# Splitting the second half of the mix/down accumulator into two tiles, reusing them as raw-weight and sum buffers, and loading the first block of x on two queues

A Trainium2 kernel in Tile, reviewed for correctness before it was run.

## The reference

~~~python
import math
import jax, jax.numpy as jnp
from jax import lax
import numpy as np
D_MODEL = 2048
BATCH = 1
SEQ = 256
DEPTH = 1
SSM_HEAD_DIM = 64
SSM_HEADS = D_MODEL // SSM_HEAD_DIM
D_SSM = SSM_HEADS * SSM_HEAD_DIM
SSM_GROUPS = 8
HEADS_PER_GROUP = SSM_HEADS // SSM_GROUPS
D_STATE = 128
CONV_WIDTH = 4
SSD_CHUNK = 128
D_XBC = D_SSM + 2 * SSM_GROUPS * D_STATE
ATT_HEAD_DIM = 128
ATT_HEADS = D_MODEL // ATT_HEAD_DIM
D_ATT = ATT_HEADS * ATT_HEAD_DIM
DILATION_PAIRS = ((128, 1), (512, 4), (2048, 16))
ATT_BLOCK = 128
D_MIX = D_SSM + D_ATT
IN_SPLITS = (D_SSM,
             D_SSM + D_XBC,
             D_SSM + D_XBC + SSM_HEADS,
             D_SSM + D_XBC + SSM_HEADS + D_ATT,
             D_SSM + D_XBC + SSM_HEADS + 2 * D_ATT)
D_IN_PROJ = D_SSM + D_XBC + SSM_HEADS + 3 * D_ATT
D_FF = 4 * D_MODEL
EPS = 1e-6
kernel_name = "hymba_ssd_dilated_swa_sqrelu"
def rmsnorm(x, w):
    xf = x.astype(jnp.float32)
    xf = xf * lax.rsqrt(jnp.mean(xf * xf, axis=-1, keepdims=True) + EPS)
    return (xf * w.astype(jnp.float32)).astype(x.dtype)
def causal_depthwise_conv(u, w, b):
    out = lax.conv_general_dilated(
        u, w[:, None, :].astype(u.dtype), window_strides=(1,),
        padding=[(CONV_WIDTH - 1, 0)],
        dimension_numbers=('NWC', 'WIO', 'NWC'),
        feature_group_count=u.shape[-1])
    return out + b.astype(u.dtype)
def ssd_chunked(xh, dt, a, bm, cm):
    b_, s_ = xh.shape[:2]
    nc = s_ // SSD_CHUNK
    def chunk(t):
        return t.reshape((b_, nc, SSD_CHUNK) + t.shape[2:])
    xc, dtc, bc, cc = chunk(xh), chunk(dt), chunk(bm), chunk(cm)
    a_cs = jnp.cumsum(dtc * a, axis=2).transpose(0, 1, 3, 4, 2)
    causal = jnp.tril(jnp.ones((SSD_CHUNK, SSD_CHUNK), dtype=bool))
    decay_in = jnp.exp(jnp.where(causal, a_cs[..., :, None] - a_cs[..., None, :], -jnp.inf))
    cb = jnp.einsum('bcign,bcjgn->bcgij', cc, bc)
    xdt = xc * dtc[..., None]
    y_diag = jnp.einsum('bcgrij,bcjgrp->bcigrp', cb[:, :, :, None] * decay_in, xdt)
    decay_to_end = jnp.exp(a_cs[..., -1:] - a_cs)
    states = jnp.einsum('bcjgn,bcgrj,bcjgrp->bcgrpn', bc, decay_to_end, xdt)
    chunk_decay = jnp.exp(a_cs[..., -1])
    def step(h, inp):
        st, dec = inp
        return h * dec[..., None, None] + st, h
    h0 = jnp.zeros(states.shape[:1] + states.shape[2:], jnp.float32)
    _, prev = lax.scan(step, h0, (jnp.swapaxes(states, 0, 1), jnp.swapaxes(chunk_decay, 0, 1)))
    prev = jnp.swapaxes(prev, 0, 1)
    y_off = jnp.einsum('bcign,bcgrpn,bcgri->bcigrp', cc, prev, jnp.exp(a_cs))
    return (y_diag + y_off).reshape(xh.shape)
def dilated_window_attention(q, k, v, window, dilation):
    b_, s_, h_, d_ = q.shape
    sd = s_ // dilation
    reach = window // dilation
    nb = -(-sd // ATT_BLOCK)
    lp = nb * ATT_BLOCK
    bd = b_ * dilation
    def decimate(t):
        t = t.reshape(b_, sd, dilation, h_, d_).transpose(0, 2, 1, 3, 4)
        t = t.reshape(bd, sd, h_, d_)
        return jnp.pad(t, ((0, 0), (0, lp - sd), (0, 0), (0, 0)))
    def with_prev(t):
        t = jnp.pad(t, ((0, 0), (ATT_BLOCK, 0), (0, 0), (0, 0)))
        t = t.reshape(bd, nb + 1, ATT_BLOCK, h_, d_)
        return jnp.concatenate([t[:, :-1], t[:, 1:]], axis=2)
    qb = decimate(q).reshape(bd, nb, ATT_BLOCK, h_, d_)
    kb = with_prev(decimate(k))
    vb = with_prev(decimate(v))
    s = jnp.einsum('bnqhd,bnkhd->bnhqk', qb, kb)
    qi = jnp.arange(ATT_BLOCK)[:, None]
    kj = jnp.arange(2 * ATT_BLOCK)[None, :]
    dist = ATT_BLOCK + qi - kj
    key_pos = (jnp.arange(nb)[:, None, None] - 1) * ATT_BLOCK + kj[None]
    mask = (dist >= 0) & (dist <= reach) & (key_pos >= 0)
    s = jnp.where(mask[None, :, None], s, -jnp.inf)
    m = jnp.max(s, axis=-1, keepdims=True)
    p = jnp.exp(s - m)
    den = jnp.sum(p, axis=-1)
    o = jnp.einsum('bnhqk,bnkhd->bnqhd', p, vb) / jnp.swapaxes(den, 2, 3)[..., None]
    lse = jnp.swapaxes(m[..., 0] + jnp.log(den), 2, 3)
    def undecimate(t):
        t = t.reshape((bd, lp) + t.shape[3:])[:, :sd]
        t = t.reshape((b_, dilation, sd) + t.shape[2:])
        return jnp.moveaxis(t, 1, 2).reshape((b_, s_) + t.shape[3:])
    return undecimate(o), undecimate(lse)
def hybrid_mixer(u, w_in, conv_w, conv_b, dt_bias, a_log, d_skip, ssm_norm_w, w_out):
    b_, s_, _ = u.shape
    f32 = jnp.float32
    proj = jnp.einsum('bsd,de->bse', u, w_in)
    z, xbc, dt_raw, q, k, v = jnp.split(proj, IN_SPLITS, axis=-1)
    xbc = jax.nn.silu(causal_depthwise_conv(xbc, conv_w, conv_b))
    xs, bm, cm = jnp.split(xbc, (D_SSM, D_SSM + SSM_GROUPS * D_STATE), axis=-1)
    xh = xs.astype(f32).reshape(b_, s_, SSM_GROUPS, HEADS_PER_GROUP, SSM_HEAD_DIM)
    dt = jax.nn.softplus(dt_raw.astype(f32) + dt_bias.astype(f32))
    dt = dt.reshape(b_, s_, SSM_GROUPS, HEADS_PER_GROUP)
    a = -jnp.exp(a_log.astype(f32)).reshape(SSM_GROUPS, HEADS_PER_GROUP)
    bm = bm.astype(f32).reshape(b_, s_, SSM_GROUPS, D_STATE)
    cm = cm.astype(f32).reshape(b_, s_, SSM_GROUPS, D_STATE)
    y = ssd_chunked(xh, dt, a, bm, cm)
    y = y + d_skip.astype(f32).reshape(SSM_GROUPS, HEADS_PER_GROUP)[:, :, None] * xh
    yg = y.reshape(b_, s_, SSM_GROUPS, -1) * jax.nn.silu(z.astype(f32)).reshape(b_, s_, SSM_GROUPS, -1)
    yg = yg * lax.rsqrt(jnp.mean(yg * yg, axis=-1, keepdims=True) + EPS)
    y_ssm = (yg.reshape(b_, s_, D_SSM) * ssm_norm_w.astype(f32)).astype(u.dtype)
    qh = q.astype(f32).reshape(b_, s_, ATT_HEADS, ATT_HEAD_DIM) * (ATT_HEAD_DIM ** -0.5)
    kh = k.astype(f32).reshape(b_, s_, ATT_HEADS, ATT_HEAD_DIM)
    vh = v.astype(f32).reshape(b_, s_, ATT_HEADS, ATT_HEAD_DIM)
    outs, lses = [], []
    for window, dilation in DILATION_PAIRS:
        o, l = dilated_window_attention(qh, kh, vh, window, dilation)
        outs.append(o)
        lses.append(l)
    wts = jax.nn.softmax(jnp.stack(lses, axis=0), axis=0)
    y_att = jnp.einsum('ibsh,ibshd->bshd', wts, jnp.stack(outs, axis=0))
    y_att = y_att.reshape(b_, s_, D_ATT).astype(u.dtype)
    y_mix = jnp.concatenate([y_ssm, y_att], axis=-1)
    return jnp.einsum('bse,ed->bsd', y_mix, w_out)
def squared_relu_mlp(u, w_up, w_down):
    hdn = jax.nn.relu(jnp.einsum('bsd,df->bsf', u, w_up))
    return jnp.einsum('bsf,fd->bsd', hdn * hdn, w_down)
def setup_inputs(seed: int = 0) -> dict:
    key = jax.random.key(seed)
    ks = jax.random.split(key, 16)
    L = DEPTH
    def gain(k, n):
        return 1.0 + 0.1 * jax.random.normal(k, (L, n), jnp.float32)
    dt0 = jnp.exp(jax.random.uniform(ks[5], (L, SSM_HEADS), jnp.float32,
                                     math.log(1e-3), math.log(1e-1)))
    dt_bias = dt0 + jnp.log(-jnp.expm1(-dt0))
    return {
        "x": jax.random.normal(ks[0], (BATCH, SEQ, D_MODEL), jnp.float32),
        "norm_mix_pre": gain(ks[1], D_MODEL),
        "w_in": jax.random.normal(ks[2], (L, D_MODEL, D_IN_PROJ), jnp.float32) * D_MODEL ** -0.5,
        "conv_w": jax.random.normal(ks[3], (L, CONV_WIDTH, D_XBC), jnp.float32) * CONV_WIDTH ** -0.5,
        "conv_b": 0.01 * jax.random.normal(ks[4], (L, D_XBC), jnp.float32),
        "dt_bias": dt_bias,
        "a_log": jnp.log(jax.random.uniform(ks[6], (L, SSM_HEADS), jnp.float32, 1.0, 16.0)),
        "d_skip": gain(ks[7], SSM_HEADS),
        "ssm_norm_w": gain(ks[8], D_SSM),
        "w_out": jax.random.normal(ks[9], (L, D_MIX, D_MODEL), jnp.float32) * D_MIX ** -0.5,
        "norm_mix_post": gain(ks[10], D_MODEL),
        "norm_mlp_pre": gain(ks[11], D_MODEL),
        "w_up": jax.random.normal(ks[12], (L, D_MODEL, D_FF), jnp.float32) * D_MODEL ** -0.5,
        "w_down": jax.random.normal(ks[13], (L, D_FF, D_MODEL), jnp.float32) * D_FF ** -0.5,
        "norm_mlp_post": gain(ks[14], D_MODEL),
    }
def reference(x, norm_mix_pre, w_in, conv_w, conv_b, dt_bias, a_log, d_skip, ssm_norm_w,
              w_out, norm_mix_post, norm_mlp_pre, w_up, w_down, norm_mlp_post):
    h = x
    for i in range(DEPTH):
        mix = hybrid_mixer(rmsnorm(h, norm_mix_pre[i]), w_in[i], conv_w[i], conv_b[i],
                           dt_bias[i], a_log[i], d_skip[i], ssm_norm_w[i], w_out[i])
        h = h + rmsnorm(mix, norm_mix_post[i])
        ff = squared_relu_mlp(rmsnorm(h, norm_mlp_pre[i]), w_up[i], w_down[i])
        h = h + rmsnorm(ff, norm_mlp_post[i])
    return h
_drawn_inputs = setup_inputs
def setup_inputs(seed=0):
    import zlib
    import numpy as np
    out = dict(_drawn_inputs(seed))
    spreads = {}
    factors = {'conv_b': 5.587}
    for name, (base, spread) in spreads.items():
        noise = np.random.default_rng([zlib.crc32(name.encode()), seed]).standard_normal(out[name].shape)
        drawn = base * np.exp(spread * noise) if base else spread * noise
        out[name] = __import__('jax').numpy.asarray(drawn.astype(out[name].dtype))
    for name, factor in factors.items():
        out[name] = (out[name] * factor).astype(out[name].dtype)
    return out
~~~

## The kernel before

This version passed the check below.

Parts that the change does not touch are left out, as marked.

~~~python
from collections import deque
from contextlib import ExitStack, contextmanager
import numpy as np
import concourse.bass as bass
import concourse.tile as tile
from concourse import mybir
from concourse._compat import with_exitstack
F32 = mybir.dt.float32
F32R = mybir.dt.float32r
BF16 = mybir.dt.bfloat16
AF = mybir.ActivationFunctionType
ALU = mybir.AluOpType
P = 128
S = 256
D = 2048
NT = S // P
NK = D // P
DSSM = 2048
NG = 8
HPG = 4
HD = 64
NST = 128
NH = 16
DH = 128
DFF = 8192
EPS = 1e-6
COL_Z = 0
COL_X = DSSM
COL_B = COL_X + DSSM
COL_C = COL_B + NG * NST
COL_DT = COL_C + NG * NST
COL_Q = COL_DT + 32
COL_K = COL_Q + NH * DH
COL_V = COL_K + NH * DH
NB = 512
KB = 2
EARLY = 5
MASKED = -1.0e30
PAIRS = ((128, 1), (512, 4), (2048, 16))
AHEAD = 1_000_000
BUFS = 5
RAWS = 4
LAG_DOWN = 3
WARM = 6
STAY = 4
SUMS = 10
FINE = 6
FIRST = 3
UP_SEVENS = (1, 3, 4, 6)
V_SEVENS = (1, 3, 5, 6)
QK_SEVENS = (1, 3, 5)
PAIRS_AHEAD = 4
# ... lines 53 to 67 left out
def hymba_layer(ctx: ExitStack, tc: tile.TileContext, x, norm_mix_pre, w_in, conv_w, conv_b, dt_bias, a_log,
# ... lines 69 to 71 left out
    w_in, w_out, w_up, w_down = w_in[0], w_out[0], w_up[0], w_down[0]
    xt = x[0].rearrange("(t p) d -> p t d", p=P)
    ot = out[0].rearrange("(t p) d -> p t d", p=P)
    cp = ctx.enter_context(tc.tile_pool(name="cp", bufs=1))
    edge = ctx.enter_context(tc.tile_pool(name="edge", bufs=1, side="right"))
    edge.tile([P, 120], F32, name="edge_r")
    wp = ctx.enter_context(tc.tile_pool(name="wp", bufs=1))
    big = ctx.enter_context(tc.tile_pool(name="big", bufs=1))
    pacc = ctx.enter_context(tc.tile_pool(name="pacc", bufs=6, space=bass.MemoryType.PSUM))
    psm = ctx.enter_context(tc.tile_pool(name="psm", bufs=2, space=bass.MemoryType.PSUM))
    dram = ctx.enter_context(tc.tile_pool(name="dram", bufs=1, space=bass.MemoryType.DRAM))
    us = []
    def new_u():
        a, b, c = (big.tile([P, n, 2, S], F32R, name=name)
# ... lines 86 to 91 left out
    sh = big.tile([P, NK, S], F32R, name="sh")
    sl = big.tile([P, NK, S], F32R, name="sl")
    att = {}
    def part(k):
        return (sh, sl, k) if k < NK else (att["h"], att["l"], k - NK)
    mid = ExitStack()
    fp = mid.enter_context(tc.tile_pool(name="fp", bufs=1))
    ident = cp.tile([P, P], F32, name="ident")
    cst = fp.tile([P, consts.shape[1] - P], F32, name="cst")
# ... lines 101 to 104 left out
    ones = cp.tile([P, P], F32, name="ones")
    half = cp.tile([P, 16], F32, name="half")
    cp.tile([P, 80], F32, name="edge_l")
    def bank():
        return pacc.tile([P, NB], F32, name="acc")
    def psmall():
        return psm.tile([P, NB], F32, name="ps")
    def rsqrt_mean(dst, sums, n):
        m = cp.tile(list(sums.shape), F32, name="rm", bufs=2)
        nc.vector.tensor_scalar(m, sums, 1.0 / n, EPS, op0=ALU.mult, op1=ALU.add)
        nc.gpsimd.tensor_tensor(dst, m, half[:, :sums.shape[1]], op=ALU.pow)
    def split(hi, lo, src, scale=None):
        if scale is None:
# ... lines 118 to 121 left out
    def fetch(src, k0, c0, step=KB, into=None, pair=None):
        raw = wp.tile([P, KB, NB], F32, name="raw", bufs=RAWS) if into is None else into
        if pair is not None:
            nc.sync.dma_start(raw[:, 0], pair)
            loaded[:] = [nc.sync.dma_start(raw[:, 1], src[(k0 + 1) * P:(k0 + 2) * P, c0:c0 + NB])]
            return raw
        for j in range(0, KB, step):
            rs = slice((k0 + j) * P, (k0 + j + step) * P)
            loaded[:] = [nc.sync.dma_start(raw[:, j:j + step], src[rs, c0:c0 + NB].rearrange("(k p) n -> p k n", p=P))]
        return raw
    loaded = []
    def tmp():
# ... lines 134 to 136 left out
        return hp.tile([P, NB], F32, name="r", bufs=4)
    def sum_tile():
        return room["sum"] if "own" in room else hp.tile([P, KB, NB], F32, name="e")
    room = {}
    def in_place_of_u():
        a, b = big.tile([P, SUMS, 2, S], F32R, name="ua"), big.tile([P, KB, 2, S], F32R, name="ub")
        room["sums"] = [a[:, k] for k in range(SUMS)] + [b[:, k] for k in range(KB)]
        c = big.tile([P, NK - SUMS - KB, NB], F32, name="uc")
        room["raw"] = [c[:, k:k + KB] for k in range(0, NK - SUMS - KB, KB)]
        room["turn"] = -RAWS
        room["acts"] = part
        sums_of.clear()
    def tiles_of(t, columns):
        return [t[:, :, c0:c0 + NB] for c0 in columns]
    def beside_up(raws, turn):
        room["sums"] = [v[:, k:k + KB] for k in range(NK // 2, NK, KB) for v in (ah, al)]
        b = hp.tile([P, NT, NB], F32, name="hb")
        room["shared"] = [[b[:, t] for t in range(NT)],
                          [hp.tile([P, NB], F32, name="wpost", bufs=2) for _ in range(NT)]]
        room["raw"], room["turn"], room["acts"], room["chain"] = raws, turn, act_u, True
        sums_of.clear()
    def beside_down():
        a = hp.tile([P, 3 * KB, 2, S], F32R, name="ha")
        b = hp.tile([P, KB, 2, S], F32R, name="hb")
        room["sums"] = [a[:, k] for k in range(3 * KB)] + [b[:, k] for k in range(KB)]
        room["sums"] += [hp.tile([P, 2, S], F32R, name="wpost", bufs=2) for _ in range(2)]
        room["raw"], room["turn"], room["acts"] = [*tiles_of(mws[1], (0, NB))], 0, part
        sums_of.clear()
    def fetch_next(src, k0, c0, pair=None):
        turn = room["turn"]
        room["turn"] += 1
        n = turn % (RAWS + len(room["raw"])) - RAWS
        into = None if turn < 0 or n < 0 else room["raw"][n]
        with ExitStack() as order:
            for last in loaded if room.get("chain") else ():
                order.enter_context(tc.issue_after(last.ins))
            return fetch(src, k0, c0, into=into, pair=pair)
    def parts():
        return [wp.tile([P, KB, NB], F32R, name=n, bufs=BUFS) for n in ("hi", "lo")]
# ... lines 176 to 181 left out
    def in_line():
        with ExitStack() as order:
            for last in line.values():
                order.enter_context(tc.issue_after(last.ins))
            yield
    def split_in_line(hi, lo, raw):
        with in_line():
            line["act"], line["dve"] = split(hi, lo, raw)
    def add_in_line(dst, a, b, op=ALU.add):
        with in_line():
# ... lines 192 to 212 left out
    places = [dram.tile([P, NB], F32, name=f"pair{i}") for i in range(PAIRS_AHEAD + 1)]
# ... lines 214 to 220 left out
    def weights(src, k0, c0, fetch=fetch):
        with tc.high_priority(offset=AHEAD):
            raw = fetch(src, k0, c0)
            hi, lo = parts()
            if fetch is fetch_next:
                split_in_line(hi, lo, raw)
                return hi, lo
            line.clear()
            with ExitStack() as order:
                while behind:
                    order.enter_context(tc.issue_after(behind.pop().ins))
                split(hi, lo, raw)
        return hi, lo
    waiting = deque()
# ... lines 235 to 240 left out
    def drain():
        while waiting:
            pump()
    def row_tile(dst, t, parts, k0, acts, begin, end):
        hi, lo = parts
        ts = slice(t * P, (t + 1) * P)
        for j in range(KB):
            a_h, a_l, r = acts(k0 * KB + j)
            nc.tensor.matmul(dst, a_h[:, r, ts], hi[:, j], start=begin and j == 0, stop=False)
            nc.tensor.matmul(dst, a_h[:, r, ts], lo[:, j], start=False, stop=False)
            product[t] = nc.tensor.matmul(dst, a_l[:, r, ts], hi[:, j], start=False, stop=end and j == KB - 1)
    def row_tiles(src, c0, ks, acc, acts, first=True, last=True, lag=0, at_end=None, pumps=1, fetch=fetch):
        held = {}
        n = len(ks)
        for i in range(n + lag):
            if i < n:
                held[i] = weights(src, ks[i] * KB, c0, fetch)
            for t, at in ((0, i), (1, i - lag)):
                if not 0 <= at < n:
                    continue
                row_tile(acc[t], t, held[at], ks[at], acts, first and at == 0, last and at == n - 1)
                if at == n - 1 and at_end:
                    at_end(t, acc[t])
            pump(pumps)
    def gemm_tokens(src, c0, acts, nk, lag=0, at_end=None, pumps=1):
        acc = [bank() for _ in range(NT)]
        row_tiles(src, c0, range(nk // KB), acc, acts, True, True, lag, at_end, pumps)
        return acc
    sums_of = {}
    def sums_of_acts(k):
        if k in sums_of:
            return sums_of[k]
        places = room["sums"][2 * len(sums_of):][:2]
        h_, l_, r = room["acts"](k * KB)
        with tc.high_priority(offset=AHEAD):
            a, c = (tmp().rearrange("p (i s) -> p i s", s=P) for _ in range(2))
# ... lines 277 to 285 left out
    def seven(src, ca, cb, k, acc, more, first, last):
        ch, cl = sums_of_acts(k)
        h_, l_, r = room["acts"](k * KB)
        with tc.high_priority(offset=AHEAD):
            raw_a = fetch_next(src, k * KB, ca)
# ... lines 291 to 309 left out
        for dst, (a_h, a_l), (hi, lo), j, own in (
# ... lines 311 to 316 left out
            nc.tensor.matmul(dst, a_l, hi[:, j], start=False, stop=own and last)
    def combine_new(dst, more):
        with tc.high_priority(offset=AHEAD):
            a, b = dst
# ... lines 321 to 338 left out
    def unit(src, n, order, last, acc, more, combine, lag=0, at_end=(None, None), first=True, ending=None,
             ready=None):
        cols = n if isinstance(n, tuple) else (n * NB, (n + 1) * NB)
        sevens = [k for k, by_seven in order if by_seven]
        for i, (k, by_seven) in enumerate(order):
            if i + 1 < len(order) and order[i + 1][1]:
                sums_of_acts(order[i + 1][0])
# ... lines 346 to 351 left out
            else:
                for b in range(2):
                    row_tiles(src, cols[b], [k], acc[b::2], room["acts"], first and i == 0, False,
                              fetch=fetch_next)
            if k == sevens[-1]:
                combine(more)
        for b in range(2):
            if b and ending:
                ended.append(ending(cols[b], last, acc))
            else:
                row_tiles(src, cols[b], last, acc[b::2], room["acts"], False, True, lag if b else 0, at_end[b],
                          fetch=fetch_last if b else fetch_next)
    def features():
# ... lines 365 to 381 left out
    def added(dst, acc):
        with tc.high_priority(offset=AHEAD):
            for f, a in enumerate(acc):
                nc.scalar.activation(dst[:, f], a[:, 1], AF.Copy)
                nc.vector.tensor_tensor(dst[:, f], a[:, 0], dst[:, f], op=ALU.add)
# ... lines 387 to 389 left out
    sq1 = cp.tile([P, NT, 4], F32, name="sq1")
    rstd = cp.tile([P, NT], F32, name="rstd")
    par = cp.tile([P, P], F32, name="par")
    cw = fp.tile([P, 4, 32], F32, name="cw")
    bias_b = fp.tile([P, 32], F32, name="bias_b")
    a_b = fp.tile([P, 32], F32, name="a_b")
    skip_b = fp.tile([P, 32], F32, name="skip_b")
# ... lines 397 to 400 left out
    xp = xp_.enter_context(tc.tile_pool(name="xp", bufs=1, side="right", reuse_waits="tile"))
    xs0 = xp.tile([P, NT, D], F32, name="xs0")
    pre = xp.tile([16, P], F32, name="pre")
    rows = xp.tile([64, P], F32, name="rows")
    crow = xp.tile([P, P], F32, name="crow")
    def warm(n):
        p = psmall()
        for _ in range(n):
            nc.tensor.matmul(p[:, 0:P], ones, ones, start=True, stop=True)
    def load_x(k0):
        cs = slice(k0 * P, (k0 + KB) * P)
        nc.sync.dma_start(xs0[:, :, cs], xt[:, :, cs])
    def load_parameters():
        for r, src in enumerate((norm_mlp_pre, ssm_norm_w)):
            nc.sync.dma_start(rows[16 * r:16 * r + 16], src[0].rearrange("(k p) -> k p", p=P))
        nc.sync.dma_start(rows[32:64], conv_b[0].rearrange("(k p) -> k p", p=P))
        nc.sync.dma_start(crow, conv_w[0].rearrange("w (k p) -> (w k) p", p=P))
        nc.sync.dma_start(cst, consts[:, P:])
        for dst, src in ((bias_b, dt_bias), (a_b, a_log), (skip_b, d_skip)):
            nc.sync.dma_start(dst, src[0].partition_broadcast(P))
    def turn_parameters():
        q = psmall()
# ... lines 423 to 427 left out
    def turn_x(k0):
        q = [psmall() for _ in range(KB)] if k0 % (2 * KB) else spare
        for f in range(KB):
            for t in range(NT):
                ks = slice((k0 + f) * P, (k0 + f + 1) * P)
                nc.tensor.transpose(q[f][:, t * P:(t + 1) * P], xs0[:, t, ks], ident)
        return q
    def split_x(k0, q, f):
        return split(u(k0 + f)[:, 0], u(k0 + f)[:, 1], q[f][:, :S], w_pre[:, k0 + f:k0 + f + 1])
    def squares(i):
        c, t = divmod(i, NT)
        junk = xp.tile([P, NB], BF16, name="junk", bufs=2)
        nc.scalar.activation(junk, xs0[:, t, c * NB:(c + 1) * NB], AF.Square, accum_out=sq1[:, t, c:c + 1])
    def first_block():
        acc = features()
        raws = {}
        def load(k0):
            raws[k0] = fetch(w_in, k0, COL_B, step=1 if k0 < FINE else KB)
        def part(k0, hi, lo, js):
            split(hi[:, js], lo[:, js], raws[k0][:, js])
        load_x(0)
        load(0)
        load_x(KB)
        load(KB)
        p = psmall()
        nc.tensor.transpose(p[:, 0:16], pre, ident[0:16, 0:16])
        nc.vector.tensor_copy(w_pre, p[:, 0:16])
        q = turn_x(0)
        warm(STAY)
        hi, lo = parts()
        for f in range(KB):
            split_x(0, q, f)
            part(0, hi, lo, slice(f, f + 1))
        for k0 in range(0, NK, KB):
            k1, k2 = k0 + KB, k0 + 2 * KB
            if k2 < NK:
                load_x(k2)
                load(k2)
            elif k2 == NK:
# ... lines 467 to 474 left out
            if k1 >= FINE:
                part(k1, hi, lo, slice(0, KB))
            for f in range(KB):
                behind[:] = split_x(k1, q, f)
                if k1 < FINE:
                    part(k1, hi, lo, slice(f, f + 1))
            if k0 >= 4:
                squares(k0 // KB - 2)
        return acc
    nc.scalar.activation(rstd, half[:, 0:NT], AF.Copy)
    with tc.high_priority(offset=2 * AHEAD), tc.manual_schedule():
        nc.sync.dma_start(ident, consts[:, 0:P])
        nc.scalar.dma_start(pre, norm_mix_pre[0].rearrange("(k p) -> k p", p=P))
        warm(WARM)
        first = first_block()
    turn_parameters()
    for i in (5, 6, 7):
        squares(i)
    xp_.close()
    sq = cp.tile([P, NT], F32, name="sq")
    nc.vector.tensor_reduce(sq, sq1, axis=mybir.AxisListType.X, op=ALU.add)
    rsqrt_mean(rstd, sq, D)
    def over_partitions(dst, col):
        p = psmall()
        for t in range(NT):
            dg = cp.tile([P, P], F32, name="dg", bufs=2)
# ... lines 501 to 503 left out
    rbc = cp.tile([P, S], F32, name="rbc")
    rbq = fp.tile([P, S], F32, name="rbq")
    mp = mid.enter_context(tc.tile_pool(name="mp", bufs=1))
    ssd = ExitStack()
    sp1 = ssd.enter_context(tc.tile_pool(name="sp1", bufs=1, side="right", reuse_waits="tile"))
    dt = fp.tile([P, NT, 32], F32, name="dt")
    dA = fp.tile([P, NT, 32], F32, name="dA")
    acs = fp.tile([P, NT, 32], F32, name="acs")
    eacs = fp.tile([P, 32], F32, name="eacs")
    toend = fp.tile([P, 32], F32, name="toend")
    acs_d = dram.tile([32, S], F32, name="acs_d")
    def steps():
        raw = sp1.tile([P, NK, 32], F32, name="raw_dt")
        nc.scalar.dma_start(raw, w_in[:, COL_DT:COL_DT + 32].rearrange("(k p) n -> p k n", p=P))
        wdt = sp1.tile([P, NK, 64], F32R, name="wdt")
        split(wdt[:, :, 0:32], wdt[:, :, 32:64], raw)
        yield
        yield
# ... lines 522 to 525 left out
        both = sp1.tile([64, S], F32, name="both")
# ... lines 527 to 531 left out
        y = sp1.tile([P, NT, 32], F32, name="dt_y")
# ... lines 533 to 535 left out
        e = sp1.tile([P, NT, 32], F32, name="dt_e")
        nc.vector.scalar_tensor_tensor(e, y, -1.0, y, op0=ALU.mult, op1=ALU.min)
        nc.scalar.activation(e, e, AF.Exp)
        r = sp1.tile([P, NT, 32], F32, name="dt_r")
        nc.vector.tensor_scalar(r, e, 2.0, None, op0=ALU.add)
        nc.vector.reciprocal(r, r)
        s = sp1.tile([P, NT, 32], F32, name="dt_s")
        nc.vector.tensor_mul(s, e, r)
        q = sp1.tile([P, NT, 32], F32, name="dt_q")
        nc.vector.tensor_mul(q, s, s)
        h = sp1.tile([P, NT, 32], F32, name="dt_h")
# ... lines 547 to 549 left out
        nc.vector.scalar_tensor_tensor(h, h, 2.0, s, op0=ALU.add, op1=ALU.mult)
        nc.vector.scalar_tensor_tensor(dt, y, 0.0, h, op0=ALU.max, op1=ALU.add)
        ea = sp1.tile([P, 32], F32, name="dt_a")
        nc.scalar.activation(ea, a_b, AF.Exp)
        yield
        for t in range(NT):
            nc.vector.scalar_tensor_tensor(dA[:, t], dt[:, t], -1.0, ea, op0=ALU.mult, op1=ALU.mult)
        yield
        yield
# ... lines 559 to 569 left out
        rowed = sp1.tile([32, S], F32, name="rowed")
        nc.vector.tensor_copy(rowed, p[:32, :S])
        nc.scalar.dma_start(acs_d, rowed)
    def conv_block(c0, ft0, acc=None):
        first = acc
        acc = acc or gemm_features(w_in, c0)
        dst = mp.tile([P, 4, S], F32, name="cT", bufs=5)
# ... lines 577 to 589 left out
    def conv(dst, ft0):
        for b in range(2):
            pad = sp1.tile([P, 2, S + 3], F32, name="pad", bufs=2)
# ... lines 593 to 603 left out
    def gate_block(c0):
        acc = gemm_tokens(w_in, c0, act_u, NK)
        dst = mp.tile([P, NT, NB], F32, name="tk", bufs=3)
# ... lines 607 to 609 left out
    def ssd_group(sp, g, bT, cT, xT, z):
        hs = slice(HPG * g, HPG * (g + 1))
        bc = sp.tile([P, HPG, S], F32, name="bc")
# ... lines 613 to 618 left out
        cbm = sp.tile([P, NT, P], F32, name="cbm")
        nc.vector.tensor_tensor(cbm, p[:, :S].rearrange("p (c i) -> p c i", c=NT),
                                triu[:, None, :].to_broadcast([P, NT, P]), op=ALU.mult)
        bn = sp.tile([P, P], F32, name="bn")
# ... lines 623 to 627 left out
        xs = sp.tile([P, NT, HPG, HD], F32, name="xs")
        nc.scalar.activation(xs.rearrange("p c r d -> p c (r d)"), p, AF.Copy)
        xdt = sp.tile([P, NT, HPG, HD], F32, name="xdt")
        for c in range(NT):
            nc.vector.tensor_tensor(xdt[:, c], xs[:, c], dt[:, c, hs, None].to_broadcast([P, HPG, HD]), op=ALU.mult)
        xdd = sp.tile([P, HPG, HD], F32, name="xdd")
        nc.gpsimd.tensor_tensor(xdd, xdt[:, 0], toend[:, hs, None].to_broadcast([P, HPG, HD]), op=ALU.mult)
# ... lines 635 to 646 left out
        st = sp.tile([P, HPG * HD], F32, name="st")
# ... lines 648 to 650 left out
        yo = sp.tile([P, HPG, HD], F32, name="yo")
# ... lines 652 to 658 left out
        yg = sp.tile([P, NT, HPG * HD], F32, name="yg")
# ... lines 660 to 662 left out
        gs = sp.tile([P, NT], F32, name="gs")
        for c in range(NT):
            junk = sp.tile([P, HPG * HD], BF16, name="gj")
            nc.scalar.activation(junk, yg[:, c], AF.Square, accum_out=gs[:, c:c + 1])
        gr = sp.tile([P, NT], F32, name="gr")
# ... lines 668 to 680 left out
    sp = ssd.enter_context(tc.tile_pool(name="sp", bufs=2, side="right", reuse_waits="tile"))
# ... lines 682 to 693 left out
    def attention(ap, h, qT, kT, v):
# ... lines 695 to 702 left out
        for j, s in enumerate(pair):
            sm = ap.tile([P, 3 * P], F32, name="sm", bufs=4)
            mx = ap.tile([P, 2], F32, name="mx", bufs=4)
            den = ap.tile([P, 2], F32, name="den", bufs=4)
            for t, (cs, mk) in enumerate(spans):
                nc.vector.tensor_tensor_reduce(sm[:, cs], s[:, cs], mk, op0=ALU.add, op1=ALU.min, scale=-1.0,
                                               scalar=3.0e38, accum_out=mx[:, t:t + 1])
                nc.scalar.activation(sm[:, cs], sm[:, cs], AF.Exp, bias=mx[:, t:t + 1], scale=-1.0,
                                     accum_out=den[:, t:t + 1])
            nc.vector.reciprocal(den, den)
            for t, (cs, mk) in enumerate(spans):
                nc.vector.tensor_scalar(sm[:, cs], sm[:, cs], den[:, t:t + 1], None, op0=ALU.mult)
            pair[j] = sm
# ... lines 716 to 723 left out
        for j, p in enumerate(turned):
            pair[j] = ap.tile([P, 3 * P], F32, name="pT", bufs=4)
# ... lines 726 to 733 left out
    def queries(c0, scale, pumps=(1,)):
        acc = gemm_features(w_in, c0, pumps=pumps)
        dst = mp.tile([P, 4, S], F32, name="cT", bufs=5)
# ... lines 737 to 747 left out
    def place_of_sums():
        room["sum"] = mp.tile([P, 4, S], F32, name="cT", bufs=5).rearrange("p (k f) s -> p k (f s)", k=KB)
# ... lines 750 to 759 left out
    def keys_by_tokens(hb, order, last, acc, more):
        room["own"] = deque(mp.tile([P, NT, NB], F32, name="tk", bufs=3)[:, t] for t in range(NT))
        if hb == 1:
            place_of_sums()
            rstq.append(mp.tile([P, NT], F32, name="rstq"))
            nc.vector.tensor_scalar(rstq[0], rstd, DH ** -0.5, None, op0=ALU.mult)
        rows, both = [], []
        def ready():
            if not more:
                more.extend(f() for f in (psmall, bank, psmall, bank))
            rows[:] = [mp.tile([P, NT, NB], F32, name="tk", bufs=3) for _ in range(2)]
            both[:] = [mp.tile([P, 4, S], F32, name="cT", bufs=5) for _ in range(2)]
# ... lines 772 to 784 left out
    def two_values(vb, acc, more):
        room["own"] = deque(mp.tile([P, NT, NB], F32, name="tk", bufs=3)[:, t] for t in range(NT))
        if vb:
            place_of_sums()
        values = [mp.tile([P, NT, NB], F32, name="tk", bufs=3) for _ in range(2)]
# ... lines 790 to 796 left out
        unit(w_v, vb, orders["v", vb], (7,), acc, more,
             lambda x: combine_new([[v[:, t] for t in range(NT)] for v in values], x), 0, (end(0), end(1)))
        return values
    def heads(hb, qT, kT, v):
# ... lines 801 to 806 left out
    bigr = ctx.enter_context(tc.tile_pool(name="bigr", bufs=1, side="right", reuse_waits="tile"))
    ah = att["h"] = bigr.tile([P, NK, S], F32R, name="ah")
    al = att["l"] = bigr.tile([P, NK, S], F32R, name="al")
    ap_ = ExitStack()
    ap = ap_.enter_context(tc.tile_pool(name="ap", bufs=2, side="right", reuse_waits="tile"))
    room["sums"] = [v[:, k:k + KB] for k in range(NK // 2, NK, KB) for v in (ah, al)]
    room["raw"], room["turn"], room["acts"] = [], 0, act_u
    waiting.append(sums_ahead())
    with tc.high_priority(offset=AHEAD):
# ... lines 816 to 831 left out
    ssq = cp.tile([P, NT, 4], F32, name="ssq")
    ssh = cp.tile([P, NT, 4], F32, name="ssh")
    rm = cp.tile([P, NT], F32, name="rmix")
    rmlp = cp.tile([P, NT], F32, name="rmlp")
    rff = cp.tile([P, NT], F32, name="rff")
# ... lines 837 to 839 left out
    def sums_but_last(sums, t):
        some = cp.tile([P, 1], F32, name="some", bufs=4)
        nc.vector.tensor_reduce(some, sums[:, t, 0:3], axis=mybir.AxisListType.X, op=ALU.add)
        nc.vector.tensor_scalar(some, some, D * EPS, None, op0=ALU.add)
        return some
    def scale_of(dst, sums, some, t):
        m = cp.tile([P, 1], F32, name="mean", bufs=2)
        nc.vector.tensor_scalar(m, sums[:, t, 3:4], some, 1.0 / D, op0=ALU.add, op1=ALU.mult)
        nc.gpsimd.tensor_tensor(dst[:, t:t + 1], m, half[:, 0:1], op=ALU.pow)
    def columns(n):
        return slice(n * NB, (n + 1) * NB)
    def in_mw(n):
        return [[mw_at(t, columns(n + b)) for t in range(NT)] for b in range(2)]
    def combine_onto(n, more):
# ... lines 854 to 865 left out
    def mixed(n, t, acc):
        cs = columns(n)
        nc.vector.tensor_tensor(mw_at(t, cs), acc, mw_at(t, cs), op=ALU.subtract if n % 2 else ALU.add)
        junk = hp.tile([P, NB], F32, name="junk")
        nc.scalar.activation(junk, mw_at(t, cs), AF.Square, accum_out=ssq[:, t, n:n + 1])
        nc.vector.tensor_mul(mw_at(t, cs), mw_at(t, cs), wpost[n])
    def mix_to_up(c0, ks, acc):
        up = [bank() for _ in range(NT)]
        banks, turned = [], {}
        weighed = hp.tile([P, NT, NB], F32, name="e")
        room_w = big.tile([P, SUMS, 2, S], F32R, name="ua").rearrange("p k b s -> p k (b s)")
        def tile_of(src, k, c0, at=None):
            raw = fetch(src, k * KB, c0)
            hi, lo = parts() if at is None else (room_w[:, at + KB * i:at + KB * (i + 1)] for i in range(2))
            split(hi, lo, raw)
            return hi, lo
        def out(t, i):
            row_tile(acc[1 + 2 * t], t, o[i], ks[i], part, False, i == len(ks) - 1)
        def weigh(i):
            w[i] = tile_of(w_up, i % 8, i // 8 * NB)
# ... lines 886 to 890 left out
        def mix_square(t, n):
            junk = hp.tile([P, NB], F32, name="junk")
# ... lines 893 to 895 left out
        def add(t, n):
            cs = columns(n)
            nc.vector.scalar_tensor_tensor(of_h(t, cs), weighed[:, t] if n == 3 else mw_at(t, cs), rm[:, t:t + 1],
                                           of_h(t, cs), op0=ALU.mult, op1=ALU.add)
        def turn(t, n):
            if len(banks) < 3:
                banks.append([bank() if banks else psmall() for _ in range(2)])
# ... lines 903 to 911 left out
        def square(t, n):
            junk = hp.tile([P, NB], F32, name="junk")
            nc.scalar.activation(junk, of_h(t, columns(n)), AF.Square, accum_out=ssh[:, t, n:n + 1])
        o, w = {}, {}
        with tc.high_priority(offset=AHEAD), tc.manual_schedule():
# ... lines 917 to 941 left out
            add(0, 1)
            turn(0, 0)
            weigh(2)
            square(0, 0)
# ... lines 946 to 949 left out
            mix(1, 3)
            turn(0, 1)
            take(0, 1)
            take(0, 2)
# ... lines 954 to 965 left out
            square(1, 0)
            turn(1, 0)
            turn(0, 2)
            take(1, 0)
            rows(0, 3)
            take(0, 4)
            take(1, 1)
            turn(1, 1)
            rows(1, 0)
            square(1, 1)
# ... lines 976 to 979 left out
            weigh(4)
            turn(1, 2)
            add(1, 3)
            take(0, 5)
            take(1, 3)
            rows(1, 2)
            rows(0, 4)
            turn(1, 3)
            square(1, 2)
            weight(0, 3)
# ... lines 990 to 994 left out
            weigh(6)
            turn(0, 3)
            rows(1, 4)
            rows(0, 5)
# ... lines 999 to 1019 left out
    for k in range(EARLY):
        for b in range(2):
            row_tiles(w_out, b * NB, [k], acc[b::2], part, k == 0, False, pumps=1,
                      fetch=fetch_next)
    assert not waiting
    ap_.close()
    nc.scalar.activation(cp.tile([P, 1], F32, name="mean", bufs=2), al[:, NK - 1, 0:1].bitcast(F32), AF.Sqrt, scale=0.0, bias=ones[:, 0:1])
    mid.close()
    hp = ctx.enter_context(tc.tile_pool(name="hp", bufs=1, reuse_waits="tile"))
    hs = []
    def new_h():
        hs[:] = [hp.tile([P, NT, n * NB], F32, name=name) for n, name in ((3, "ha"), (1, "hb"))]
    def of_h(t, cs):
        i, c0 = divmod(cs.start, 3 * NB)
        return hs[i][:, t, c0:c0 + cs.stop - cs.start]
    mws = [None, None]
    def new_mw(i, dt=F32):
        mws[i] = hp.tile([P, NT, D // 2], dt, name=f"mw{i}")
        return mws[i]
    def mw_at(t, cs):
        i, c0 = divmod(cs.start, D // 2)
        return mws[i][:, t, c0:c0 + cs.stop - cs.start]
    hp.tile([P, S], F32, name="edge_h")
    new_h()
    new_mw(0)
    new_mw(1)
    wpost = {}
    def load_wpost(src, n):
        wpost[n] = hp.tile([P, NB], F32, name="wpost", bufs=2)
        nc.scalar.dma_start(wpost[n], src[0][columns(n)].partition_broadcast(P))
    for n in range(2):
        load_wpost(norm_mix_post, n)
    nc.scalar.dma_start(hs[0], xt[:, :, :3 * NB])
    nc.scalar.dma_start(hs[1], xt[:, :, 3 * NB:])
    more = [psmall(), bank(), psmall(), bank()]
    def whole(n):
        def at_end(t, a):
            with tc.high_priority(offset=2 * AHEAD):
                mixed(n, t, a)
        return at_end
    unit(w_out, 0, orders["out", 0], (14, 15), acc, more,
         lambda x: combine_new(in_mw(0), x), 0, (whole(0), whole(1)), first=False)
    for n in (2, 3):
        load_wpost(norm_mix_post, n)
# ... lines 1064 to 1066 left out
    def hidden(k, r):
        nc.scalar.activation(r, r, AF.Square)
        d_h, d_l, i = part(k)
        split(d_h[:, i:i + 2], d_l[:, i:i + 2], r)
    def first_hidden(t, acc):
        ts = slice(t * P, (t + 1) * P)
        r = hp.tile([P, NB], F32, name="r", bufs=4)
        nc.vector.tensor_scalar(r, acc, 0.0, rmlp[:, t:t + 1], op0=ALU.max, op1=ALU.mult)
        nc.scalar.activation(r, r, AF.Square)
        yield
# ... lines 1077 to 1080 left out
    unit(w_out, 2, orders["out", 2], (11, 13, 14, 15), acc, more,
         lambda x: combine_new(in_mw(2), x), ending=mix_to_up)
    begun = ended.pop()
    over_partitions(rbc, rmlp)
    h_d = dram.tile([P, NT, D], F32, name="h_d")
    def finish(t, acc):
        with tc.high_priority(offset=(1 + t) * AHEAD):
            cs = columns(3)
            m, some = (cp.tile([P, 1], F32, name="mean", bufs=2) for _ in range(2))
            nc.vector.tensor_scalar(some, first3[t], 1.0 / D, None, op0=ALU.mult)
            nc.vector.tensor_add(mw_at(t, cs), acc, mw_at(t, cs))
            junk = hp.tile([P, NB], F32, name="junk")
# ... lines 1093 to 1095 left out
            if t:
# ... lines 1097 to 1099 left out
                dg = cp.tile([P, P], F32, name="dg", bufs=2)
# ... lines 1101 to 1105 left out
            pieces = (slice(512, 768), slice(768, 1024), slice(1024, 1536), slice(1536, 2048))
            for n, cs in enumerate(pieces if t else (columns(0), *pieces)):
                nc.vector.scalar_tensor_tensor(of_h(t, cs), mw_at(t, cs), rff[:, t:t + 1], of_h(t, cs),
                                               op0=ALU.mult, op1=ALU.add)
                (nc.sync if t else (nc.sync, nc.scalar)[n % 2]).dma_start(ot[:, t, cs], of_h(t, cs))
    def onto(n):
        def at_end(t, acc):
            m = mw_at(t, columns(n))
            nc.vector.tensor_tensor(m, acc, m, op=ALU.subtract if n % 2 else ALU.add)
        return at_end
    def copies(dst, src, step):
        for n in range(4):
            for t in range(NT):
                with tc.issue_after((line.get("act") or product[1]).ins):
                    nc.scalar.dma_start(dst(t, columns(n)), src(t, columns(n)))
                if (n * NT + t + 1) % step == 0:
                    yield
    def out_of_place():
        yield from copies(in_dram, of_h, 4)
        beside_up([*(v for m in mws for v in tiles_of(m, (0, NB)))], -2 * RAWS)
        for k in UP_SEVENS:
            sums_of_acts(k)
            yield
    def in_dram(t, cs):
        return h_d[:, t, cs]
    def up_end(fb, b):
        def at_end(t, acc):
            with tc.high_priority(offset=AHEAD):
                r = tmp() if t else hp.tile([P, NB], F32, name="junk")
                nc.vector.tensor_tensor(r, acc, room["shared"][b][t], op=ALU.subtract if b else ALU.add)
                nc.scalar.activation(r, r, AF.Relu, scale=rmlp[:, t:t + 1])
                nc.scalar.activation(r, r, AF.Square)
            waiting.append(turned(t, 4 * fb, r, acc, 1 - b))
        return at_end
    def turned(t, k, r, p, later):
        for _ in range(later):
            yield
        ts = slice(t * P, (t + 1) * P)
        with tc.high_priority(offset=AHEAD):
            with tc.issue_after(product[0].ins), tc.issue_after(product[1].ins):
                for f in range(4):
                    nc.tensor.transpose(p[:, f * P:(f + 1) * P], r[:, f * P:(f + 1) * P], ident)
            d_h, d_l, i = part(k)
            split(d_h[:, i:i + 4, ts], d_l[:, i:i + 4, ts], p.rearrange("p (f s) -> p f s", f=4))
    waiting.appendleft(out_of_place())
    acc = gemm_features(w_up, NB, begun)
    for b in range(2):
        r = hp.tile([P, 2, S], F32, name="r", bufs=4)
        added(r, acc[2 * b:2 * b + 2])
        nc.vector.scalar_tensor_tensor(r, r, 0.0, rbc[:, None, :].to_broadcast([P, 2, S]), op0=ALU.max, op1=ALU.mult)
        hidden(4 + 2 * b, r)
    drain()
    acc, more = [bank() for _ in range(2 * NT)], [psmall(), bank(), psmall(), bank()]
    for hf in range(2):
        if hf:
            a = hp.tile([P, 3 * KB, NB], F32, name="ha")
            beside_up([*(a[:, k:k + KB] for k in range(0, 3 * KB, KB))], 0)
        for fb in range(0 if hf else 2, 8, 2):
            unit(w_ups[hf], fb, orders[("up", hf), fb], (7,), acc, more,
                 lambda x: combine_new(room["shared"], x), 0, (up_end(fb, 0), up_end(fb + 1, 1)))
            acc, more = more, acc
        if hf == 0:
            beside_down()
            unit(w_down, 0, orders[("down", 0), 0], (14, 15), acc, more,
                 lambda x: combine_new(in_mw(0), x), 0, (onto(0), onto(1)))
            room["raw"], room["turn"] = [], 0
            m = new_mw(1, F32R)
            room["sums"] += [m[:, t, c0:c0 + NB].rearrange("p (b s) -> p b s", b=2) for c0 in (0, NB) for t in range(NT)]
            unit(w_down, 2, orders[("down", 0), 2], (12, 14, 15), more, acc,
                 lambda x: (new_mw(1), combine_new(in_mw(2), x)), 0, (onto(2), onto(3)))
    new_h()
    room["chain"] = False
    def complete(n):
        def at_end(t, acc):
            m = mw_at(t, columns(n))
            nc.vector.tensor_add(m, acc, m)
            junk = hp.tile([P, NB], F32, name="junk")
            nc.scalar.activation(junk, m, AF.Square, accum_out=ssq[:, t, n:n + 1])
            nc.vector.tensor_mul(m, m, wpost[n])
            if n == 2:
                first3[t] = sums_but_last(ssq, t)
        return at_end
# ... lines 1188 to 1190 left out
    unit(w_downs[1], 0, orders[("down", 1), 0], (14, 15), acc, more,
         lambda x: combine_onto(0, x), 0, (complete(0), complete(1)))
    for n in (2, 3):
        load_wpost(norm_mlp_post, n)
    waiting.append(copies(of_h, in_dram, 1))
    unit(w_downs[1], 2, orders[("down", 1), 2], (10, 12, 14, 15), more, acc,
         lambda x: combine_onto(2, x), LAG_DOWN, (complete(2), finish))
_INS = ['x', 'norm_mix_pre', 'w_in', 'conv_w', 'conv_b', 'dt_bias', 'a_log', 'd_skip', 'ssm_norm_w', 'w_out',
        'norm_mix_post', 'norm_mlp_pre', 'w_up', 'w_down', 'norm_mlp_post']
def kernel(**inputs):
# ... lines 1201 to 1206 left out
    for name, a in given.items():
        arrays[f"in_{name}_dram"] = a
        args.append(nc.dram_tensor(f"in_{name}_dram", a.shape, mybir.dt.from_np(a.dtype), kind="ExternalInput").ap())
    args.append(nc.dram_tensor("out_0_dram", (1, S, D), F32, kind="ExternalOutput").ap())
# ... lines 1211 to 1215 left out
~~~

## The change

The accumulator `mw1` is divided into two tiles of one 512-column block each. During the second `w_down` unit of the first half, one then holds F32R activation sums while the other gives `fetch_next` an extra landing place for raw weights. Just before the combine, both are taken again as F32 accumulators. Separately, the first 256 columns of `x` are fetched earlier, one token tile on the sync queue and one on the scalar queue, so the opening transposes can start sooner.

~~~diff
--- before.py
+++ after.py
@@ -159,9 +159,9 @@
         a = hp.tile([P, 3 * KB, 2, S], F32R, name="ha")
         b = hp.tile([P, KB, 2, S], F32R, name="hb")
         room["sums"] = [a[:, k] for k in range(3 * KB)] + [b[:, k] for k in range(KB)]
         room["sums"] += [hp.tile([P, 2, S], F32R, name="wpost", bufs=2) for _ in range(2)]
-        room["raw"], room["turn"], room["acts"] = [*tiles_of(mws[1], (0, NB))], 0, part
+        room["raw"], room["turn"], room["acts"] = [mws[1], mws[2]], 0, part
         sums_of.clear()
     def fetch_next(src, k0, c0, pair=None):
         turn = room["turn"]
         room["turn"] += 1
@@ -444,9 +444,8 @@
         def load(k0):
             raws[k0] = fetch(w_in, k0, COL_B, step=1 if k0 < FINE else KB)
         def part(k0, hi, lo, js):
             split(hi[:, js], lo[:, js], raws[k0][:, js])
-        load_x(0)
         load(0)
         load_x(KB)
         load(KB)
         p = psmall()
@@ -484,8 +483,10 @@
     nc.scalar.activation(rstd, half[:, 0:NT], AF.Copy)
     with tc.high_priority(offset=2 * AHEAD), tc.manual_schedule():
         nc.sync.dma_start(ident, consts[:, 0:P])
         nc.scalar.dma_start(pre, norm_mix_pre[0].rearrange("(k p) -> k p", p=P))
+        for t, queue in enumerate((nc.sync, nc.scalar)):
+            queue.dma_start(xs0[:, t, 0:KB * P], xt[:, t, 0:KB * P])
         warm(WARM)
         first = first_block()
     turn_parameters()
     for i in (5, 6, 7):
@@ -1031,19 +1032,20 @@
         hs[:] = [hp.tile([P, NT, n * NB], F32, name=name) for n, name in ((3, "ha"), (1, "hb"))]
     def of_h(t, cs):
         i, c0 = divmod(cs.start, 3 * NB)
         return hs[i][:, t, c0:c0 + cs.stop - cs.start]
-    mws = [None, None]
+    mws = {}
     def new_mw(i, dt=F32):
-        mws[i] = hp.tile([P, NT, D // 2], dt, name=f"mw{i}")
+        mws[i] = hp.tile([P, NT, NB if i else 2 * NB], dt, name=f"mw{i}")
         return mws[i]
     def mw_at(t, cs):
-        i, c0 = divmod(cs.start, D // 2)
+        i = max(0, cs.start // NB - 1)
+        c0 = cs.start - (i + 1) * NB if i else cs.start
         return mws[i][:, t, c0:c0 + cs.stop - cs.start]
     hp.tile([P, S], F32, name="edge_h")
     new_h()
-    new_mw(0)
-    new_mw(1)
+    for i in range(3):
+        new_mw(i)
     wpost = {}
     def load_wpost(src, n):
         wpost[n] = hp.tile([P, NB], F32, name="wpost", bufs=2)
         nc.scalar.dma_start(wpost[n], src[0][columns(n)].partition_broadcast(P))
@@ -1121,9 +1123,9 @@
                 if (n * NT + t + 1) % step == 0:
                     yield
     def out_of_place():
         yield from copies(in_dram, of_h, 4)
-        beside_up([*(v for m in mws for v in tiles_of(m, (0, NB)))], -2 * RAWS)
+        beside_up([*tiles_of(mws[0], (0, NB)), mws[1], mws[2]], -2 * RAWS)
         for k in UP_SEVENS:
             sums_of_acts(k)
             yield
     def in_dram(t, cs):
@@ -1146,8 +1148,13 @@
                 for f in range(4):
                     nc.tensor.transpose(p[:, f * P:(f + 1) * P], r[:, f * P:(f + 1) * P], ident)
             d_h, d_l, i = part(k)
             split(d_h[:, i:i + 4, ts], d_l[:, i:i + 4, ts], p.rearrange("p (f s) -> p f s", f=4))
+    def onto_new_mw(more):
+        room["raw"], room["turn"] = [], 0
+        new_mw(1)
+        new_mw(2)
+        combine_new(in_mw(2), more)
     waiting.appendleft(out_of_place())
     acc = gemm_features(w_up, NB, begun)
     for b in range(2):
         r = hp.tile([P, 2, S], F32, name="r", bufs=4)
@@ -1167,13 +1174,12 @@
         if hf == 0:
             beside_down()
             unit(w_down, 0, orders[("down", 0), 0], (14, 15), acc, more,
                  lambda x: combine_new(in_mw(0), x), 0, (onto(0), onto(1)))
-            room["raw"], room["turn"] = [], 0
-            m = new_mw(1, F32R)
-            room["sums"] += [m[:, t, c0:c0 + NB].rearrange("p (b s) -> p b s", b=2) for c0 in (0, NB) for t in range(NT)]
+            room["raw"], room["turn"] = [new_mw(2)], 0
+            room["sums"] += [v.rearrange("p (b s) -> p b s", b=2) for v in (new_mw(1, F32R)[:, t] for t in range(NT))]
             unit(w_down, 2, orders[("down", 0), 2], (12, 14, 15), more, acc,
-                 lambda x: (new_mw(1), combine_new(in_mw(2), x)), 0, (onto(2), onto(3)))
+                 onto_new_mw, 0, (onto(2), onto(3)))
     new_h()
     room["chain"] = False
     def complete(n):
         def at_end(t, acc):
~~~

## The check

The check is the build for the chip, then a run in the instruction-level simulator with its race detector on. The run must end, and the outputs must be finite and agree with the reference within bounds. The ways it can end:

A. it passes
B. a data race: two accesses to the same memory (SBUF, PSUM or DRAM) that nothing orders, a PSUM bank conflict among them
C. a semaphore race: a wait that different increments can meet, or an increment or clear that is not ordered with a wait and can change what the wait sees
D. deadlock or hang: instructions wait on each other for ever, whether the build finds the cycle, the simulator stops, or the run times out
E. NaN or inf turns up in an output or on the way
F. wrong values: finite, but they differ from the reference by more than the check allows
G. a read of memory that was never written or still holds another tile's data, or an access out of bounds
H. the build refuses the kernel: no space, an operand or instruction that the hardware rules do not allow, or a check of the builder such as low-precision accumulation
I. the chip stops the program with an error

## The review, before the run

**Index arithmetic of the split.** `i = max(0, cs.start // NB - 1)` maps starts 0, 512 and 768 to tile 0, 1024 to tile 1 and 1536 to tile 2. The offsets are 0, 512, 768, 0 and 0. Every visible slice, including the pieces in `finish`, stays inside one tile. The total is still 16 KiB per partition.

**Raw rings.** `mws[1]` and `mws[2]` are `[P, NT, NB]`, which equals `[P, KB, NB]`, so they fit `fetch`. `beside_up` still gets four places and `beside_down` two. Tile orders each DMA after the previous split of the same tile. In the second down unit, `[new_mw(2)]` is first written at turn 4, once the old `mw2` is released. `onto_new_mw` empties the ring before retaking the tile, and every split of that tile precedes it in the code. Safe.

**First x load.** The two DMAs write disjoint halves `xs0[:, t, 0:256]`. They cover exactly what `load_x(0)` covered, and they come before `turn_x(0)` in the manual schedule. `pre` is still first written before `xs0`. Safe.

**Combine.** `in_mw(2)` is evaluated after the two `new_mw` calls, and `onto(2)` and `onto(3)` look up `mws` when called. They reach the new tiles. Safe.

**Places for sums: the least trusted place.** The line is
`room["sums"] += [v.rearrange("p (b s) -> p b s", b=2) for v in (new_mw(1, F32R)[:, t] for t in range(NT))]`.

Only `range(NT)` is evaluated once in the inner generator. Its element expression, `new_mw(1, F32R)[:, t]`, runs once per `t`, so two tiles are made. Call them A (t = 0) and B (t = 1). Both carry the name `mw1` in `hp`, which has `bufs=1`, so they share one slot. The old code called `m = new_mw(1, F32R)` once and sliced `m`.

`beside_down` supplies 6 places from `ha`, 2 from `hb` and 2 from `wpost`. That is 10 places, or five sums. The sixth sum takes `room["sums"][10:12]`, which is `[A[:, 0], B[:, 1]]`: the high part lies in A and the low part in B.

B gets the slot at its first write, which needs A released, and A is released only after all its accessors. Those include the matmuls in `seven` that use the high part for `j = 0` and `j = 1`. Each accumulation also uses the low part, in `nc.tensor.matmul(dst, a_l, hi[:, j], ...)`.

The write of B waits for the release of A. If `split` forms the low part as source minus high part, the instruction writing B also reads A, so it waits for itself. No priority or reordering resolves this. Tile finds slot deadlocks at build time.

This needs a sixth sum in `orders[("down", 0), 2]`. That list is not shown, but extending `room["sums"]` between the two units only makes sense if the second uses more than five sums. If it used seven, the places would run out while the code is traced, because only 12 exist instead of 14. That would be a builder error before scheduling, and is less likely.

**Numerics.** The arithmetic and its order are unchanged, and `combine_new` writes both accumulator tiles fully before `onto` reads them.

Chances: A 6%, B 1%, C 1%, D 82%, E 1%, F 1%, G 3%, H 4%, I 1%.

Forecast: D

## The result

The version deadlocked.

~~~text
DeadlockException: Deadlock detected!
Tile uc_11921 (needed by I-12123, InstDMACopy from kernel.py::130) is waiting for a slot of tag 'uc' (without tag= or offset=, a tile's tag is its name) of pool 'big' (bufs=1); all of that tag's slots are held by uc_7349.
Tile mw1_9717 (needed by I-10146, InstTensorTensor from kernel.py::119) is waiting for a slot of tag 'mw1' (without tag= or offset=, a tile's tag is its name) of pool 'hp' (bufs=1); all of that tag's slots are held by mw1_9716.
Tile hi_10370 (needed by I-10372, InstActivation from kernel.py::118) is waiting for a slot of tag 'hi' (without tag= or offset=, a tile's tag is its name) of pool 'wp' (bufs=5); all of that tag's slots are held by hi_10199, hi_10203, hi_10260, hi_10334, hi_10352.
Tile raw_10440 (needed by I-10441, InstDMACopy from kernel.py::125) is waiting for a slot of tag 'raw' (without tag= or offset=, a tile's tag is its name) of pool 'wp' (bufs=4); all of that tag's slots are held by raw_10368, raw_10400, raw_10418, raw_10436.
If the tiles on a line above must be live at the same time, raise bufs= for their tag or give some of them another tag.
  line 1217, in kernel: with tile.TileContext(nc) as tc:
~~~

## The repair

A later version passed the same check. Against the failing version:

~~~diff
--- before.py
+++ after.py
@@ -1170,19 +1170,20 @@
         for fb in range(0 if hf else 2, 8, 2):
             unit(w_ups[hf], fb, orders[("up", hf), fb], (7,), acc, more,
                  lambda x: combine_new(room["shared"], x), 0, (up_end(fb, 0), up_end(fb + 1, 1)))
             acc, more = more, acc
         if hf == 0:
             beside_down()
             unit(w_down, 0, orders[("down", 0), 0], (14, 15), acc, more,
                  lambda x: combine_new(in_mw(0), x), 0, (onto(0), onto(1)))
             room["raw"], room["turn"] = [new_mw(2)], 0
-            room["sums"] += [v.rearrange("p (b s) -> p b s", b=2) for v in (new_mw(1, F32R)[:, t] for t in range(NT))]
+            m = new_mw(1, F32R)
+            room["sums"] += [m[:, t].rearrange("p (b s) -> p b s", b=2) for t in range(NT)]
             unit(w_down, 2, orders[("down", 0), 2], (12, 14, 15), more, acc,
                  onto_new_mw, 0, (onto(2), onto(3)))
     new_h()
     room["chain"] = False
     def complete(n):
         def at_end(t, acc):
             m = mw_at(t, columns(n))
             nc.vector.tensor_add(m, acc, m)
             junk = hp.tile([P, NB], F32, name="junk")
~~~

## Why

**The fault.** It is one line of the change:

`room["sums"] += [v.rearrange("p (b s) -> p b s", b=2) for v in (new_mw(1, F32R)[:, t] for t in range(NT))]`

In the inner generator only `range(NT)` is evaluated once. The element expression `new_mw(1, F32R)[:, t]` runs for each `t`, so two tiles are made. `new_mw` names both `mw1`, and `hp` has `bufs=1`, so both need the same single slot. The version before the change called `m = new_mw(1, F32R)` once and sliced `m`.

**The tiles in code order.** The tool's neighbouring numbers fit two calls in a row: `mw1_9716` is the tile of t = 0 and `mw1_9717` that of t = 1. `beside_down` lists 6 + 2 + 2 = 10 places, which serve five sums. The sixth sum takes `room["sums"][10:12]`, so its high part lies in `mw1_9716` and its low part in `mw1_9717`.

The high part is written first and takes the slot. The next writer is the stuck I-10146, an `InstTensorTensor` from line 119. Counting lines puts 118 and 119 inside `split`. Line 118 is an `InstActivation` that writes a `hi` tile elsewhere in the message, so line 119 is very likely the write of the low part.

**Who waits for whom.** The earlier tile `mw1_9716` holds the slot, and the later `mw1_9717` waits for it. The holder is released only after all its accessors. If line 119 subtracts the high part from the source, I-10146 is itself one of them and waits for itself. The matmuls of `seven` that read the high part are accessors too, and they share banks with `nc.tensor.matmul(dst, a_l, hi[:, j], ...)`, which needs the low part. A high-part matmul that follows a low-part one in its bank is only kept in queue order behind it, without a wait. The first path would close the cycle.

**The other lines of the message.** The waits on `hi` and `raw` concern tiles numbered above I-10146. They fit weight tiles prepared ahead, whose matmuls are stuck behind the missing sum. `uc_11921` is numbered later still and waits for the older `uc_7349`, which fits work that was never reached. These look like consequences. The passing repair supports that, since it changes nothing about those tags.

**The repair.** `m = new_mw(1, F32R)` makes one tile, and `m[:, t]` gives both places inside it. Both parts are then live in one slot and nothing waits for a second one. This is a cure: the sums get the two places the line was meant to supply, and no check is loosened. The diff holds nothing else. The early `x` loads, `mw_at`, the new raw places and `onto_new_mw` all stay in the version that passes, so none of them causes the deadlock by itself.

**Not settled.** The body of `split`, part of `sums_of_acts`, most of `seven` and `orders` are not printed, so which part lies in which tile and how the cycle closes are inferred. The tool's hint of a larger `bufs=` for `mw1` would take more space; not run.

## On a chip

The fault never reaches a chip, because the builder stops with `DeadlockException` while the TileContext is closing and no program exists. The two places are `[:, 0]` of one tile and `[:, 1]` of the other, so in one shared slot their bytes would not even overlap; what fails is the slot bookkeeping. This rests on the code's slices and the tool message; no run on a chip is shown.

## The review in hindsight

The review named the line, the mechanism and the letter. The deciding step was to ask how often each part of the nested generator is evaluated: "runs once per `t`, so two tiles are made." It then counted places, 6 + 2 + 2, and found that the sixth sum straddles both tiles: "`[A[:, 0], B[:, 1]]`". The tool message bears this out, with `mw1_9717` waiting for `mw1_9716` at an `InstTensorTensor` inside `split`.

The review made its forecast depend on a sixth sum in an order list that is left out, and it gave the reason for expecting one. The message confirms that the sixth pair of places was used. Its side branch, that seven sums would run out of places, is closed by the repair, which also supplies 12 places and passes.

It did not mention that the two slices cover disjoint bytes of a shared slot. That matters for judging harm on a chip, not for the forecast.

## What to carry to other kernels

When a tile allocation moves into a comprehension or generator, count how often the allocating call runs: the outermost iterable is evaluated once, but the element expression runs anew for every item that reaches it. Compare that count with `bufs` for the tile's name. In this code `beside_down` makes two `wpost` tiles the same way with `bufs=2`, while two `mw1` tiles in a pool of `bufs=1` deadlocked. Values that must be live together can be slices of one tile, allocated once and bound to a name.
